# A change to a kernel

A Trainium2 kernel in raw Bass. Each change is traced through the code before it is run; then its result is given, and at the end why.

## The inputs

From the reference program:

~~~python
D_MODEL = 1024
BATCH = 1
SEQ = 256
DEPTH = 2
N_HEADS_A = 8
HEAD_DIM_A = 64
D_A = N_HEADS_A * HEAD_DIM_A
ATTN_PATTERNS = ((128, 1), (512, 4), (2048, 16))
ATTN_BLOCK = 128
NUM_BUCKETS = 32
MAX_DISTANCE = 2048
N_HEADS_M = 4
HEAD_DIM_M = 128
D_M = N_HEADS_M * HEAD_DIM_M
CONV_K = 4
MLSTM_CHUNK = 128
P_IN = 3 * D_A + 2 * D_M
D_FF = 2816
N_EXPERTS = 8
TOP_K = 2
D_FF_E = 3584
N_DENSE = (DEPTH + 1) // 2
N_MOE = DEPTH // 2
ALPHA = (2.0 * DEPTH) ** 0.25
BETA = (8.0 * DEPTH) ** -0.25
LN_EPS = 1e-5
CONV_CH = D_MODEL // 4
CONV_WIDTH = 31
MOBA_HEADS = 4
MOBA_HEAD_DIM = D_MODEL // 16
MOBA_WIDTH = MOBA_HEADS * MOBA_HEAD_DIM
MOBA_BLOCK = 256
MOBA_TOPK = 3
MOBA_Q_CHUNK = 64
GLA_HEADS = 4
GLA_WIDTH = D_MODEL // 2
GLA_DV = GLA_WIDTH // GLA_HEADS
GLA_DK = GLA_DV // 2
GLA_GATE_RANK = 16
GLA_TAU = 16.0
GLA_CHUNK = 32
MIX_WIDTH = CONV_CH + MOBA_WIDTH + GLA_WIDTH
FFN_CONV_WIDTH = 3
NORM_EPS = 1e-6
NEG_INF = -1e30
COL_A = 2 * CONV_CH
COL_B = 3 * MOBA_WIDTH
def setup_inputs(seed=0):
    out = dict(first_inputs(seed))
    for name, value in second_inputs(seed + 1).items():
        if name != "x":
            out[name + "_2"] = value
    return out
def setup_inputs(seed=0):
    import zlib
    import numpy as np
    out = dict(_drawn_inputs(seed))
    spreads = {}
    factors = {'b_gate': 8.0,
     'conv_b': 2.947,
     'm_norm_g': 6.485,
     'router_b': 7.921,
     'conv_b_2': 2.705,
     'conv_ln_b_2': 6.216,
     'gla_gate_b_2': 2.734,
     'ffn_conv_b_2': 3.057}
    for name, (base, spread) in spreads.items():
        noise = np.random.default_rng([zlib.crc32(name.encode()), seed]).standard_normal(out[name].shape)
        drawn = base * np.exp(spread * noise) if base else spread * noise
        out[name] = __import__('jax').numpy.asarray(drawn.astype(out[name].dtype))
    for name, factor in factors.items():
        out[name] = (out[name] * factor).astype(out[name].dtype)
    return out
~~~

## The kernel

This version passes the check below. Parts that the changes do not touch are left out, as marked.

~~~python
from contextlib import ExitStack
import numpy as np
import concourse.bass as bass
from concourse import mybir
ALU = mybir.AluOpType
ACT = mybir.ActivationFunctionType
F32 = mybir.dt.float32
F32R = mybir.dt.float32r
BF16 = mybir.dt.bfloat16
I32 = mybir.dt.int32
AX_X = mybir.AxisListType.X
P = 128
TT = 2
S = TT * P
D = 1024
KC = D // P
# ... lines 17 to 21 left out
HA, HDA = 8, 64
DA = HA * HDA
HM, HDM = 4, 128
DM = HM * HDM
# ... lines 26 to 31 left out
HB, HDB = 4, 64
# ... lines 33 to 38 left out
AHEAD = 2
# ... lines 40 to 44 left out
MOE_STEPS = D_FF_E // FFC
# ... lines 46 to 53 left out
SCATTER_STEP, PUT_STEP, DISPATCH_STEP = 2, 7, 9
QUARTERS = ((0, 0), (0, 1), (1, 0), (1, 1))
QUARTER_BANKS = (0, 1, 3, 0)
# ... lines 57 to 64 stand in the diff
NUM_BANK = (2, 6)
FROW = 32
ROWS1 = 40
CONV_B_COL, GATE_B_COL, GAIN_M_COL = 16, 20, 36
WO_UNITS = ((0, 256), (256, 256), (512, 256), (768, 128), (896, 128))
assert 10 + len(MERGE_UNITS) + len(WO_UNITS) == MIX1_UNITS
# ... lines 71 to 79 left out
def constants():
# ... lines 81 to 108 left out
    assert all(a.shape[1] == sum(g.values()) for a, g in zip(packed, GROUPS))
    return packed, onehot
class Count:
    def __init__(self, const, terms=()):
        self.const, self.terms = const, tuple(terms)
# ... lines 114 to 126 left out
    def turns(self, ring):
        assert all(k % ring == 0 for _, k in self.terms)
# ... lines 129 to 142 left out
def build(nc, A, out):
    ctx = ExitStack()
    with ctx:
        def sb(name, shape, dt=F32, scope=None):
            return (scope or ctx).enter_context(nc.sbuf_tensor(name, shape, dt))
        S_ = Signals(nc, ctx)
        bias_rows = nc.dram_tensor("bias_rows", (HA * BUCKET_W,), F32, kind="Internal").ap()
# ... lines 150 to 155 left out
        yA_hi = sb("yA_hi", [P, 4, S], F32R)
        yA_lo = sb("yA_lo", [P, 4, S], F32R)
        with ExitStack() as shared:
            wqk = sb("wqk", [P, 12, HDM], scope=shared)
# ... lines 160 to 162 left out
        stat = sb("stat", [P, 192])
        norm_gb = sb("norm_gb", [P, 2, D])
        K = {}
        def const_tile(name, group, scope=None):
            t = sb(name, [P, sum(group.values())], scope=scope)
# ... lines 168 to 174 left out
        with ExitStack() as b1:
            cst1 = const_tile("cst1", CONST1, b1)
            bias = sb("bias", [P, HA, S], scope=b1)
# ... lines 178 to 180 left out
            with ExitStack() as m1:
# ... lines 182 to 187 left out
                with ExitStack() as s:
                    wt0 = sb("wt0", [P, HM, S], scope=s)
                    wt1 = sb("wt1", [P, HM, P], scope=s)
                xmT = sb("xmT", [P, HM, CONV_K - 1 + S], scope=m1)
                xcT = sb("xcT", [P, HM, S], scope=m1)
                with ExitStack() as s:
                    pT1 = sb("pT1", [P, 2, 3, P], scope=s)
                    ht = sb("ht", [P, TT, HM, HDM], scope=s)
                qT = sb("qT", [P, HM, S], scope=m1)
                kT = sb("kT", [P, HM, S], scope=m1)
                with ExitStack() as s:
                    ga = sb("ga", [P, KC, S], scope=s)
                with ExitStack() as s:
                    bvec = sb("bvec", [HA, BUCKET_W], scope=s)
                    onehot_sb = sb("onehot_sb", [BUCKETS, BUCKET_W], scope=s)
                    relrow = sb("relrow", [BUCKETS, HA], scope=s)
                qmT = sb("qmT", [P, HM, S], scope=m1)
                kmT = sb("kmT", [P, HM, S], scope=m1)
                with ExitStack() as s:
                    gm = sb("gm", [P, KC, S], scope=s)
# ... lines 208 to 210 left out
                sc0 = sb("sc0", [P, HA, P], scope=m1)
                sc1 = sb("sc1", [P, HA, S], scope=m1)
                with ExitStack() as s:
                    vT = sb("vT_place", [P, HM, S], scope=s)
                zg = sb("zg", [P, TT, DM], scope=m1)
                vA = sb("vA", [P, TT, DM], scope=m1)
# ... lines 217 to 241 left out
        with ExitStack() as b2:
# ... lines 243 to 250 left out
            with ExitStack() as m2:
# ... lines 252 to 265 left out
                with ExitStack() as s:
                    qbT = sb("qbT", [P, 2, S], scope=s)
                    kbT = sb("kbT", [P, 2, S], scope=s)
                    vb = sb("vb", [P, TT, HB * HDB], scope=s)
                    sb0 = sb("sb0", [P, HB, P], scope=s)
                    sb1 = sb("sb1", [P, HB, S], scope=s)
                    pT2 = sb("pT2", [P, 2, 3, P], scope=s)
# ... lines 273 to 294 left out
        def bank(b, *shape):
            n = int(np.prod(shape))
            v = ps[:, b:b + -(-n // HALF), :].rearrange("p b n -> p (b n)")[:, 0:n]
            if len(shape) == 2:
                v = v.rearrange("p (a b) -> p a b", a=shape[0])
            if len(shape) == 3:
                v = v.rearrange("p (a b c) -> p a b c", a=shape[0], b=shape[1])
            return v
# ... lines 303 to 305 left out
        def _(sp):
            def load(u, src, width, passed=False):
# ... lines 308 to 311 left out
                dst = raw[:, slot, 0:width].rearrange("p (k n) -> p k n", k=src.shape[1])
                sp.dma_start(dst, src).then_inc(raw_landed[slot], 16)
# ... lines 314 to 343 left out
            def expert_step(item, e, before, j):
                _, at = moe_step(item, j)
# ... lines 346 to 364 left out
            with sp.Fori(0, 2) as L:
# ... lines 366 to 370 left out
                for m, (kind, c) in enumerate(MERGE_UNITS):
                    if kind in br:
                        load(u + (10 + m), columns(br[kind], HALF * c, HALF), UW)
                    else:
                        load(u + (10 + m), columns(w_gate, D * (kind == "gm") + 256 * c, 256), UW)
# ... lines 376 to 407 left out
        def _(pool):
# ... lines 409 to 414 left out
            pool.dma_start(bias_rows.rearrange("(h n) -> h n", h=HA), bvec[:]).then_inc(S_.bias_stored, 16)
            pool.wait_ge(S_.bias_stored, 16)
            pool.dma_start(shifted[:], bass.AP(tensor=bias_rows.tensor, offset=0, ap=[[1, P], [BUCKET_W, HA], [1, S]]))\
# ... lines 418 to 445 left out
            with pool.Fori(0, 2) as L:
# ... lines 447 to 452 left out
                p2 = lambda dst, src: pool.dma_start(dst, src).then_inc(S_.p2_loaded, 16)
# ... lines 454 to 463 left out
                p2(gain_b[:], over(A["moba_out_g_2"][L], HB * HDB))
# ... lines 465 to 469 left out
                def tap(k, dst):
                    for c in range(2):
                        pool.tensor_scalar(dst[:, c, :], avT[:, c, k:k + S], cols2[:, 2 * k + c:2 * k + c + 1], None, ALU.mult)
# ... lines 473 to 483 left out
        def _(pe):
            def unit_parts(u, k, n):
                pe.wait_ge(S_.lo_ready, u.value(plus=RAW + 1))
                slot = u.const % SPL
                return [w[:, slot, 0:k * n].rearrange("p (k n) -> p k n", k=k) for w in (w_hi, w_lo)]
            def product(out, lhs, rhs, first, last):
# ... lines 490 to 502 stand in the diff
                for t in range(TT):
                    for k, c in enumerate(chunks):
                        m = product(outs[t], [v[:, t * P:(t + 1) * P] for v in c], [v[:, k, :] for v in w],
# ... lines 506 to 508 left out
            yA_chunks = [(yA_hi[:, k, :], yA_lo[:, k, :]) for k in range(4)]
            yM_chunks = [(yM_hi[:, k, :], yM_lo[:, k, :]) for k in range(4)]
            def transpose_x(src, count):
                for b in range(4):
                    o = bank(4 + b, 2, TT, P)
                    for c in range(2):
                        for t in range(TT):
                            m = pe.transpose(o[:, c, t, :], src[:, t, (2 * b + c) * P:(2 * b + c + 1) * P], ident)
# ... lines 517 to 525 left out
            def feed_forward(u, steps, count, hh, hl, sig):
                def up(at, b):
                    project_T(at, b)
# ... lines 529 to 550 left out
                        down(at + 2, q, j + -1)
                for j in range(2 * pairs + 1, steps):
                    at = u + (2 + STEP * (j - 1))
# ... lines 554 to 561 stand in the diff
                    if h >= 2:
                        pe.wait_ge(s_ready, L * heads + (h - 1))
                    pe.transpose(o[:, 0, :], sc[0][:, h, :], ident)
                    pe.transpose(o[:, 1, :], sc[1][:, h, 0:P], ident)
                    pe.transpose(o[:, 2, :], sc[1][:, h, P:S], ident).then_inc(s_psum, 1)
                def values(h):
                    pe.wait_ge(s_ready, L * heads + (h + 1))
                    b, cols = pT[:, h % 2], slice(h * w, (h + 1) * w)
                    o0, o1 = [ps[:, b_, cols] for b_ in out_bank]
# ... lines 571 to 582 stand in the diff
                    for c in range(2):
                        for t in range(TT):
                            m = pe.transpose(o[:, c, t, :], src(t, 2 * b + c), ident)
                    m.then_inc(done, 1)
            def mixer1(L, u):
                def bank_free(g):
                    if g >= 2:
                        pe.wait_ge(S_.proj1_out, L * OUT1 + (g - 1))
                def T(n):
                    bank_free(n)
                    project_T(u + n, n % 2)
                def tok(n):
                    bank_free(n)
                    project_tok(u + n, [bank(n % 2, TT, 256)[:, t, :] for t in range(TT)], x_chunks, 256)
                def values():
                    pe.wait_ge(S_.p1_loaded, L * 96 + 96)
                    pe.sem_inc(S_.pe_passed, 1)
                    pe.wait_ge(S_.proj1_out, L * OUT1 + 2)
                    for h in range(HM):
                        pe.matmul(bank(2, HM, S)[:, h, :], wqk[:, 8 + h, :], xmT[:, h, CONV_K - 1:], start=True, stop=True)
                    for t in range(TT):
                        for h in range(HM):
                            at = CONV_K - 1 + t * P
                            m = pe.matmul(ps[:, 4 + t, h * P:(h + 1) * P], xmT[:, h, at:at + P], wqk[:, 8 + h, :],
                                          start=True, stop=True)
                    m.then_inc(S_.v_m_psum, 1)
                def relative_bias():
# ... lines 610 to 613 left out
                    for h in range(HA):
                        m = pe.matmul(bank(4, HA, S)[:, h, :], K["flip"], shifted[:, h, :], start=True, stop=True)
# ... lines 616 to 625 left out
                def gates():
                    pe.wait_ge(S_.qk_m_ready, L + 1)
                    for c in range(12):
                        m = pe.matmul(ps[0:FROW + 4, 6, 0:S], w_if[:, c, :], (qmT, kmT, vT)[c // 4][:, c % 4, :],
# ... lines 630 to 636 left out
                def early_scores():
                    pe.wait_ge(S_.proj1_out, L * OUT1 + 6)
                    for h in range(HA):
# ... lines 640 to 644 left out
                def late_scores():
                    pe.wait_ge(S_.scores1_in, L * 3 + 2)
# ... lines 647 to 653 left out
                def decay_columns():
# ... lines 655 to 661 left out
                    for h in range(HM):
                        m = pe.matmul(bank(6, HM, S)[:, h, :], ident[0:HM, h:h + 1].to_broadcast([HM, P]), rowu[:],
                                      start=True, stop=True)
                    m.then_inc(S_.mu_psum, 1)
                def mlstm_scores():
                    pe.wait_ge(S_.wt_ready, L + 1)
                    pe.wait_ge(S_.pT1_ready, L * HA + HA)
                    for h in range(HM):
                        pe.matmul(bank(6, HM, S)[:, h, :], kmT[:, h, 0:P], qmT[:, h, :], start=True, stop=True)
                    for h in range(HM):
                        m = pe.matmul(ps[:, 3, h * P:(h + 1) * P], kmT[:, h, P:S], qmT[:, h, P:S], start=True, stop=True)
                    m.then_inc(S_.sT_psum, 1)
                def numerators():
                    pe.wait_ge(S_.sT_ready, L + 1)
                    E1 = HDM + 1
                    for t in range(TT):
                        for h in range(HM):
                            o = ps[:, NUM_BANK[t] + h // 2, (h % 2) * E1:(h % 2 + 1) * E1]
                            m = pe.matmul(o, wt0[:, h, t * P:(t + 1) * P], vme[:, 0, h, :], start=True, stop=t == 0)
                            if t:
                                m = pe.matmul(o, wt1[:, h, :], vme[:, 1, h, :], start=False, stop=True)
# ... lines 683 to 699 left out
                values()
# ... lines 701 to 709 left out
                tok(6)
                early_scores()
                input_rows()
                tok(7)
# ... lines 714 to 733 stand in the diff
                    if kind in ("ga", "gm"):
                        bank_free(g)
                        project_T(at, g % 2)
                        g += 1
                    else:
                        if (kind, c) == ("m", 0):
                            pe.wait_ge(S_.yT_lo_ready, L * 4 + 4)
                        if (kind, c) == ("m", 1):
                            pe.wait_ge(S_.gated_ready, L + 1)
                        branch(at, yA_chunks if kind == "a" else yM_chunks, BRANCH_BANK[kind, c])
                for n, (c0, w) in enumerate(WO_UNITS):
                    o = [ps[:, 2 * t + c0 // HALF, c0 % HALF:c0 % HALF + w] for t in range(TT)]
                    if n:
                        project_tok(u + (22 + n), o, x_chunks, w)
                        continue
# ... lines 749 to 872 left out
            def mixer2(L, u):
                pe.wait_ge(S_.xn_ready, L * 2 + 6)
                transpose_x(xn, L * 8 + 28)
                def bank_free(n):
                    if n >= 4:
                        pe.wait_ge(S_.proj2_out, L * 11 + (n - 3))
                def tok(n):
                    bank_free(n)
                    project_tok(u + n, [bank(n % 4, TT, 256)[:, t, :] for t in range(TT)], x_chunks, 256)
                def T(n):
                    bank_free(n)
                    project_T(u + n, n % 4)
# ... lines 885 to 898 left out
                tok(4)
# ... lines 900 to 905 left out
                for h in range(HB):
# ... lines 907 to 910 left out
                for h in range(HB):
# ... lines 912 to 918 left out
                T(6)
                tok(7)
                tok(8)
# ... lines 922 to 928 stand in the diff
                    for c in range(2):
                        m = pe.transpose(ps[:, 0, (2 * t + c) * P:(2 * t + c + 1) * P], kdT[:, c, t * P:(t + 1) * P], ident)
                m.then_inc(S_.kd_psum, 1)
# ... lines 932 to 938 left out
                pe.wait_ge(S_.pT2_ready, L * HB + HB)
# ... lines 940 to 995 left out
            pe.matmul(ps[0:HA, 0, 0:BUCKET_W], relrow[:], onehot_sb[:], start=True, stop=True).then_inc(S_.bvec_psum, 1)
# ... lines 997 to 1015 left out
        def _(act):
            def split(u, width=UW):
                act.wait_ge(raw_landed[u.const % RAW], u.turns(RAW).value(16, 16))
                act.wait_ge(S_.unit_used, u.value(plus=1))
                act.activation(w_hi[:, u.const % SPL, 0:width], raw[:, u.const % RAW, 0:width], ACT.Copy)\
                   .then_inc(S_.hi_ready, 1)
            def split_next(u):
                for n in range(AHEAD):
# ... lines 1024 to 1026 left out
            def x_parts(count):
                for b in range(4):
                    act.wait_ge(S_.xT_psum, count + b + 1)
                    act.activation(xT_hi[:, 2 * b:2 * b + 2, :], bank(4 + b, 2, S), ACT.Copy).then_inc(S_.xT_hi_ready, 1)
            def y_parts(first, dst, psum, count, done):
                for b in range(2):
                    act.wait_ge(psum, count + b + 1)
                    act.activation(dst[:, 2 * b:2 * b + 2, :], bank(first + b, 2, S), ACT.Copy).then_inc(done, 1)
# ... lines 1035 to 1037 left out
            def feed_forward(u, steps, count, hh, sig, gated):
                def step(j, at, odd, dyn, first):
# ... lines 1040 to 1044 left out
                    act.activation(hh[:, odd], sig["h"][:, odd].rearrange("p (c n) -> p c n", c=2), ACT.Copy)\
# ... lines 1046 to 1058 left out
            def conv2(at, odd, dyn, after):
                act.wait_ge(S_.h2_ready, dyn.value(plus=1))
                used(at)
                act.activation(u_a[:, odd, :, 2:], bank(4 + 2 * odd, 2, S), ACT.Copy).then_inc(S_.ua_ready, 1)
                split(after)
                used(at + 1)
                act.activation(u_g[:, odd, :, 2:], bank(5 + 2 * odd, 2, S), ACT.Copy).then_inc(S_.ug_ready, 1)
# ... lines 1066 to 1074 stand in the diff
                    out(n, xmT[:, 2 * n:2 * n + 2, CONV_K - 1:], bank(n, 2, S))
                act.wait_ge(S_.p1_cols_psum, L + 1)
                act.activation(cols1[:], ps[:, 7, 0:ROWS1], ACT.Copy).then_inc(S_.p1_cols_ready, 1)
# ... lines 1078 to 1080 left out
                act.activation(vT[:], bank(2, HM, S), ACT.Copy)
                for t in range(TT):
                    m = act.activation(vme[:, t, :, 0:HDM], bank(4 + t, HM, HDM), ACT.Copy)
# ... lines 1084 to 1087 left out
                for c in range(4):
                    m = act.activation(xcT[:, c, :], xcT[:, c, :], ACT.Silu, bias=cols1[:, CONV_B_COL + c:CONV_B_COL + c + 1])
# ... lines 1090 to 1094 left out
                act.activation(qmT[:], bank(2, HM, S), ACT.Copy)
                act.activation(kmT[:], bank(4, HM, S), ACT.Copy).then_inc(S_.qk_m_ready, 1)
# ... lines 1097 to 1099 left out
                act.activation(rowx[:], ps[0:FROW + 4, 6, 0:S], ACT.Identity, bias=b_if[:])
# ... lines 1101 to 1103 left out
                act.activation(rowe[:], rowe[:], ACT.Exp, scale=-1.0)
                act.drain()
                act.activation(rowe[:], rowe[:], ACT.Ln, bias=1.0).then_inc(S_.f_ln, 1)
                split(u + 9)
                out(6, vA[:, :, 0:256], bank(0, TT, 256))
                act.wait_ge(S_.smax1, L * 2 + 1)
                for h in range(HA):
                    m = act.activation(sc0[:, h, :], sc0[:, h, :], ACT.Exp, bias=stat[:, 160 + h:161 + h])
                m.then_inc(S_.expd1, 1)
                split(u + 10)
                out(7, vA[:, :, 256:512], bank(1, TT, 256))
                act.wait_ge(S_.am_psum, L + 1)
                act.activation(stat[:, 16:24], ps[:, 2, 0:8], ACT.Copy)
                act.activation(stat[:, 24:32], ps[:, 2, 8:16], ACT.Exp, scale=-1.0).then_inc(S_.am_ready, 1)
                act.wait_ge(S_.smax1, L * 2 + 2)
                for h in range(HA):
                    m = act.activation(sc1[:, h, :], sc1[:, h, :], ACT.Exp, bias=stat[:, 168 + h:169 + h])
                m.then_inc(S_.expd1, 1)
                act.drain()
                act.wait_ge(S_.wt_in, L + 1)
                for h in range(HM):
                    act.activation(wt0[:, h, P:S], bank(6, HM, S)[:, h, P:S], ACT.Exp, bias=stat[:, 16 + h:17 + h], scale=-1.0)
                for h in range(HM):
                    act.activation(wt0[:, h, 0:P], wt0[:, h, 0:P], ACT.Exp, bias=stat[:, 16 + h:17 + h])
# ... lines 1128 to 1151 stand in the diff
                                               scale=cols1[:, GAIN_M_COL + c_:GAIN_M_COL + c_ + 1])
                            if c_ % 2:
                                m.then_inc(S_.yT_hi_ready, 1)
                    if kind in ("ga", "gm"):
                        used(u + (10 + m_))
                        v, b0 = (ga, GATE_B_COL) if kind == "ga" else (gm, GATE_B_COL + KC)
                        for i in range(2):
                            m = act.activation(v[:, 2 * c + i, :], bank(g % 2, 2, S)[:, i, :], ACT.Sigmoid,
# ... lines 1160 to 1165 stand in the diff
                for n, (c0, w) in enumerate(WO_UNITS):
                    k = n + AHEAD
                    split(u + (22 + k), KC * WO_UNITS[k][1] if k < len(WO_UNITS) else UW)
                layer_norm_root(L * 3 + 2)
                x_parts(L * 8 + 4)
            def layer_norm_root(count):
                square_root(S_.sqrt_in, S_.sqrt_out, count, stat[:, 120:122])
            def router():
                act.wait_ge(S_.rexp_in, 1)
                act.activation(rt[:, 0], rt[:, 0], ACT.Exp).then_inc(S_.rexp_out, 1)
            def experts(extra):
                def tokens(item):
                    act.wait_ge(S_.xg_psum, item.value(plus=1))
                    for b in range(2):
                        act.activation(xg_hi[:, 4 * b:4 * b + 4, :], bank(b, 4, P), ACT.Copy).then_inc(S_.xg_hi_ready, 1)
# ... lines 1181 to 1183 left out
                def hidden_part(n):
                    act.wait_ge(S_.heT_psum, n.value(plus=1))
                    act.activation(hT_hi[:, 0, 0, :], ps[:, 7, 0:S], ACT.Copy).then_inc(S_.heT_hi_ready, 1)
                def expert_out(last_unit):
                    used(last_unit)
                    act.activation(eo_hi[:], bank(4, D), ACT.Copy).then_inc(S_.eo_hi_ready, 1)
                def step(item, j, follows=True):
# ... lines 1191 to 1198 left out
                    if j == PUT_STEP + 1:
                        act.wait_ge(S_.put_psum, item.value(plus=1))
                        act.activation(put[:], bank(3, TT, P), ACT.Copy).then_inc(S_.put_ready, 1)
                def late(item, last):
                    for j in range(EARLY, MOE_STEPS):
                        step(item, j)
                    if not last:
                        _, at = moe_step(item, MOE_STEPS - 1)
                        used(at + 1)
                        tokens(item + 1)
                act.activation(stat[:, 5:6], ones[:, 0:1], ACT.Copy).then_inc(S_.silue_ready, 1)
                act.activation(stat[:, 7:8], ones[:, 0:1], ACT.Copy).then_inc(S_.put_ready, 1)
# ... lines 1211 to 1227 left out
            def mixer2(L, u):
                square_root(S_.sqrt2_in, S_.sqrt2_out, L * 5 + 1, stat[:, 120:122])
                x_parts(L * 8 + 16)
                def out(n):
                    split(u + (n + AHEAD))
                    used(u + n)
                out(0)
                act.activation(avT[:, :, CW - 1:], bank(0, 2, S), ACT.Copy).then_inc(S_.proj2_out, 1)
                out(1)
                act.activation(agT[:], bank(1, 2, S), ACT.Sigmoid).then_inc(S_.proj2_out, 1)
                act.wait_ge(S_.p2_cols_psum, L + 1)
                act.activation(cols2[:], ps[:, 7, 0:250], ACT.Copy).then_inc(S_.p2_cols_ready, 1)
                act.wait_ge(S_.g16_psum, L + 1)
                act.activation(gT[:], ps[0:16, 6, 0:S], ACT.Copy).then_inc(S_.g16_ready, 1)
                out(2)
                act.activation(qbT[:], bank(2, 2, S), ACT.Copy).then_inc(S_.proj2_out, 1)
                out(3)
                act.activation(kbT[:], bank(3, 2, S), ACT.Copy).then_inc(S_.proj2_out, 1)
                out(4)
                act.activation(vb[:], bank(0, TT, 256), ACT.Copy).then_inc(S_.proj2_out, 1)
                out(5)
                act.activation(qcT[:], bank(1, 2, S), ACT.Copy, scale=float(GDK) ** -0.5).then_inc(S_.proj2_out, 1)
                out(6)
                act.activation(kcT[:], bank(2, 2, S), ACT.Copy).then_inc(S_.proj2_out, 1)
                out(7)
                act.activation(vc[:, :, 0:256], bank(3, TT, 256), ACT.Copy).then_inc(S_.proj2_out, 1)
                act.wait_ge(S_.smax2, L + 1)
                act.activation(sb0[:], sb0[:], ACT.Exp)
                act.activation(sb1[:], sb1[:], ACT.Exp).then_inc(S_.expd2, 1)
# ... lines 1257 to 1259 left out
                act.activation(egT[:], egT[:], ACT.Exp, scale=-1.0)
                act.drain()
                act.activation(egT[:], egT[:], ACT.Ln, bias=1.0).then_inc(S_.gln_ready, 1)
                out(8)
                act.activation(vc[:, :, 256:512], bank(0, TT, 256), ACT.Copy).then_inc(S_.proj2_out, 1)
                act.wait_ge(S_.cum_ready, L + 1)
                act.activation(egT[:], cumT[:], ACT.Exp, scale=1.0 / TAU)
                act.activation(laT[:], cumT[:], ACT.Exp, scale=-1.0 / TAU)
                act.activation(dec[:], stat[:, 128:144].rearrange("p (c n) -> p c n", c=2), ACT.Exp, scale=1.0 / TAU)\
                   .then_inc(S_.gexp_ready, 1)
                act.wait_ge(S_.rest_ready, L + 1)
                act.activation(cumT[:], cumT[:], ACT.Exp, scale=1.0 / TAU).then_inc(S_.gexp_ready, 1)
# ... lines 1272 to 1275 left out
                for h in range(HB):
                    act.wait_ge(S_.pT2_psum, L * HB + (h + 1))
                    if h >= 2:
                        act.wait_ge(S_.pv2, L * HB + (h - 1))
                    act.activation(pT2[:, h % 2], bank(6 + h % 2, 3, P), ACT.Copy).then_inc(S_.pT2_ready, 1)
                square_root(S_.sqrt2_in, S_.sqrt2_out, L * 5 + 2, stat[:, 112:120])
                act.wait_ge(S_.yb_psum, L + 1)
                act.activation(yA_hi[:, 2:4, :], bank(6, 2, S), ACT.Copy).then_inc(S_.yT2_hi_ready, 1)
                act.wait_ge(S_.kd_psum, L + 1)
                act.activation(kd[:].rearrange("p t c n -> p (t c n)"), ps[:, 0, :], ACT.Copy).then_inc(S_.kd_ready, 1)
# ... lines 1286 to 1289 left out
                for c in range(2):
                    act.activation(cvT[:, c, :], cvT[:, c, :], ACT.Silu, scale=cols2[:, 64 + c:65 + c], bias=cols2[:, 66 + c:67 + c])
                act.drain()
                act.activation(yA_hi[:, 0:2, :], cvT[:], ACT.Copy).then_inc(S_.yT2_hi_ready, 1)
                act.wait_ge(S_.o_psum, L + 1)
                act.activation(rv[:], bank(5, 4, S), ACT.Square).then_inc(S_.osq_ready, 1)
                square_root(S_.sqrt2_in, S_.sqrt2_out, L * 5 + 4, stat[:, 96:104])
                for q in range(2):
                    act.wait_ge(S_.oc_ready, L * 2 + (q + 1))
                    act.activation(yM_hi[:, 2 * q:2 * q + 2, :], oc[:, 2 * q:2 * q + 2, :], ACT.Copy).then_inc(S_.yT2_hi_ready, 1)
                for n in range(4):
                    split(u + (11 + n + AHEAD))
# ... lines 1302 to 1304 left out
            act.activation(stat[:, 0:1], ones[:, 0:1], ACT.Copy).then_inc(S_.hi_ready, RAW)
            act.wait_ge(S_.bvec_psum, 1)
            act.activation(bvec[:], ps[0:HA, 0, 0:BUCKET_W], ACT.Copy).then_inc(S_.bvec_ready, 1)
# ... lines 1308 to 1331 left out
        def _(dve):
            def split(u, width=UW):
                dve.wait_ge(S_.hi_ready, u.value(plus=RAW + 1))
                dve.tensor_tensor(w_lo[:, u.const % SPL, 0:width], raw[:, u.const % RAW, 0:width],
                                  w_hi[:, u.const % SPL, 0:width].bitcast(F32), ALU.subtract).then_inc(S_.lo_ready, 1)
# ... lines 1337 to 1347 left out
            def y_parts(first, dst, hi, ready, count, done):
                for b in range(2):
                    dve.wait_ge(ready, count + b + 1)
                    dve.tensor_tensor(dst[:, 2 * b:2 * b + 2, :], bank(first + b, 2, S), hi[:, 2 * b:2 * b + 2, :].bitcast(F32),
                                      ALU.subtract).then_inc(done, 1)
            def col(a, n=1):
                return stat[:, a:a + n]
# ... lines 1355 to 1416 left out
            def less_max(sc, mx):
                dve.reduce_max(mx, sc, AX_X)
                dve.drain()
                return dve.tensor_tensor(sc, sc, spread(mx, 2, sc.shape[2]), ALU.subtract)
            def convolve1(L):
                dve.wait_ge(S_.proj1_out, L * OUT1 + 2)
                dve.wait_ge(S_.p1_cols_ready, L + 1)
                for k in range(CONV_K):
                    for c in range(HM):
                        src, w = xmT[:, c, k:k + S], cols1[:, 4 * k + c:4 * k + c + 1]
                        if k == 0:
                            m = dve.tensor_scalar(xcT[:, c, :], src, w, None, ALU.mult)
                        else:
                            m = dve.scalar_tensor_tensor(xcT[:, c, :], src, w, xcT[:, c, :], ALU.mult, ALU.add)
# ... lines 1431 to 1433 left out
            def mixer1(L, u):
                def biased(tile, heads, b, step):
                    dve.wait_ge(S_.scores1, L * 3 + step)
                    n, per = P * (tile + 1), len(heads) // 2
                    for q in range(2):
                        hs = slice(heads[0] + q, heads[-1] + 1, 2)
                        m = dve.scalar_tensor_tensor((sc0, sc1)[tile][:, hs, :], bank(b + q, per, n), HDA ** -0.5,
                                                     bias[:, hs, S - n:S], ALU.mult, ALU.add)
                    m.then_inc(S_.scores1_in, 1)
                def negative_max(sc, mx):
                    dve.drain()
                    dve.reduce_max(mx, sc, AX_X)
                    dve.drain()
                    dve.tensor_scalar(mx, mx, -1.0, None, ALU.mult).then_inc(S_.smax1, 1)
# ... lines 1448 to 1454 left out
                dve.memset(vme[:, :, :, HDM:], 1.0)
                split(u + 5)
                with dve.If(L == 0):
                    dve.wait_ge(S_.start_loaded, 32)
                    dve.wait_ge(S_.bias_psum, 1)
                    dve.tensor_tensor(bias[:], bank(4, HA, S), spread(K["winmask"], 1, HA), ALU.add).then_inc(S_.bias_done, 1)
# ... lines 1461 to 1474 left out
                dve.tensor_tensor_scan(rowu[:], unit, ps[0:HM, 6, S:2 * S], 0.0, ALU.mult, ALU.max)
                dve.drain()
                dve.tensor_tensor(rowm[:], rowx[0:HM, :], rowu[:], ALU.add).then_inc(S_.rows_ready, 1)
                negative_max(sc0[:], col(160, 8))
                split(u + 10)
                biased(1, range(4, 8), 4, 3)
                negative_max(sc1[:], col(168, 8))
                dve.wait_ge(S_.mu_psum, L + 1)
                mu = bank(6, HM, S)
                dve.scalar_tensor_tensor(wt0[:, :, 0:P], mu[:, :, 0:P], -1.0, spread(K["future"], 1, HM), ALU.mult, ALU.add)
                dve.scalar_tensor_tensor(wt1[:], mu[:, :, P:S], -1.0, spread(K["future"], 1, HM), ALU.mult, ALU.add)\
                   .then_inc(S_.wt_in, 1)
                split(u + 11)
# ... lines 1488 to 1508 stand in the diff
                num = [ps[:, NUM_BANK[t] + h // 2, (h % 2) * E1:(h % 2) * E1 + HDM] for t, h in pairs]
                for t in range(TT):
                    for b in range(2):
                        dve.tensor_copy(col(32 + 4 * t + 2 * b, 2), ps[:, NUM_BANK[t] + b, HDM:2 * E1:E1])
# ... lines 1513 to 1524 left out
                var = col(56, 16).rearrange("p (i two) -> p i two", two=2)[:, :, 1:2].rearrange("p i o -> p (i o)")
                dve.tensor_tensor(col(48, 8), col(40, 8), col(40, 8), ALU.mult)
                dve.drain()
# ... lines 1528 to 1534 stand in the diff
                dve.tensor_tensor(col(48, 8), col(48, 8), col(40, 8), ALU.mult)
                dve.drain()
# ... lines 1537 to 1543 stand in the diff
                    dve.wait_ge(S_.xT_hi_ready, L * 12 + 4 + b + 1)
                    q = slice(2 * b, 2 * b + 2)
                    dve.tensor_tensor(xT_lo[:, q, :], ga[:, q, :], xT_hi[:, q, :].bitcast(F32), ALU.subtract)\
# ... lines 1547 to 1555 stand in the diff
                                                         cols1[:, GAIN_M_COL + c_:GAIN_M_COL + c_ + 1],
                                                         yM_hi[:, c_, :].bitcast(F32), ALU.mult, ALU.subtract)
                            if c_ % 2:
                                m.then_inc(S_.yT_lo_ready, 1)
                    if kind == "a":
                        used(at)
                        q = slice(4 * c, 4 * c + 4)
                        m = dve.tensor_tensor(ga[:, q, :], ga[:, q, :], bank(BRANCH_BANK[kind, c], 4, S), ALU.mult)
                        if c:
                            m.then_inc(S_.gated_ready, 1)
                    if kind == "m":
                        for half in range(2):
# ... lines 1568 to 1573 left out
                            dve.tensor_tensor(gm[:, q, :], gm[:, q, :], bank(BRANCH_BANK[kind, c] + half, 2, S), ALU.mult)
                            dve.drain()
                            dve.tensor_tensor(ga[:, q, :], ga[:, q, :], gm[:, q, :], ALU.add).then_inc(S_.merged_ready, 1)
# ... lines 1577 to 1579 left out
                for n, (c0, w) in enumerate(WO_UNITS):
                    k = n + AHEAD
# ... lines 1582 to 1586 left out
            def router():
# ... lines 1588 to 1609 left out
                dve.memset(stat[:, 6:7], 0.0).then_inc(S_.chosen_ready, 1)
# ... lines 1611 to 1627 left out
                dve.tensor_scalar(extra_sb[:], stat[0:1, 102:103], float(P), 1.0, ALU.is_gt, ALU.mult).then_inc(S_.extra_ready, 1)
# ... lines 1629 to 1634 left out
            def experts(extra):
# ... lines 1636 to 1677 left out
                dve.memset(stat[:, 6:7], 0.0).then_inc(S_.eo_lo_ready, 1)
# ... lines 1679 to 1705 left out
            def mixer2(L, u):
# ... lines 1707 to 1743 left out
                less_max(sb1[:], col(164, 4)).then_inc(S_.smax2, 1)
# ... lines 1745 to 1749 left out
                for n in range(6, 11):
                    if n == 8:
# ... lines 1752 to 1757 left out
                        dve.memset(stat[:, 0:1], 0.0).then_inc(S_.prob2, 2)
# ... lines 1759 to 1779 left out
                dve.wait_ge(S_.pv2, L * HB + HB)
# ... lines 1781 to 1830 left out
                dve.tensor_tensor(yA_lo[:, 0:2, :], cvT[:], yA_hi[:, 0:2, :].bitcast(F32), ALU.subtract).then_inc(S_.yT2_lo_ready, 1)
# ... lines 1832 to 1890 left out
            dve.memset(stat[:, 1:2], 0.0).then_inc(S_.h1_ready, 2)
            dve.memset(stat[:, 2:3], 0.0).then_inc(S_.h2_ready, 2)
            dve.memset(stat[:, 3:4], 0.0).then_inc(S_.lo_ready, RAW)
            dve.memset(stat[:, 4:5], 0.0).then_inc(S_.xn_ready, 1)
# ... lines 1895 to 1938 left out
~~~

## The check

Each version is built for the chip and then run in the instruction-level simulator with its race detector on. The run must end, and the outputs must be finite and agree with the reference within bounds. A version can fail by a data race, a semaphore race, a deadlock, NaN or inf, wrong values, a read of memory that it has not written, or a refusal by the build. The simulator fills memory that was never written with NaN and refuses most reads of bytes that still belong to an earlier tile. The race detector takes semaphore waits and drains, with what follows from them, as order. Queue order serves between TensorE's matmuls and transposes, except in the row-tile case below; on another engine it does not order a compute instruction's write after an earlier compute instruction's read, whatever the distance. It also counts as data races, when nothing orders them, two engines on one PSUM bank and 32-partition quadrant, reads included; two matmuls from different row tiles of one tiling mode into one bank and quadrant; and two Pool instructions in which different Q7 cores both read or both write the same 16 partitions, the cores being counted from each operand's start partition. A wait on an engine's compute instruction covers its earlier compute instructions. Most reads of SBUF or PSUM bytes last written under another tensor's name are refused, padding included.

## Change 1, to the kernel above

~~~diff
--- before.py
+++ after.py
@@ -57,8 +57,7 @@
 def moe_step(item, j):
     n = item * MOE_STEPS + j
     return n, n * STEP + (MOE_UNIT0 - 1)
-MERGE_UNITS = (("ga", 0), ("ga", 1), ("ga", 2), ("ga", 3), ("gm", 0), ("gm", 1), ("a", 0), ("gm", 2), ("gm", 3), ("a", 1),
-               ("m", 0), ("m", 1))
+MERGE_UNITS = tuple((kind, c) for kind, n in (("ga", 4), ("gm", 4), ("a", 2), ("m", 2)) for c in range(n))
 BRANCH_BANK = {("a", 0): 2, ("a", 1): 6, ("m", 0): 4, ("m", 1): 6}
 GATES = sum(kind in ("ga", "gm") for kind, _ in MERGE_UNITS)
 OUT1 = 10 + GATES
@@ -490,13 +489,15 @@
                 pe.matmul(out, lhs[0], rhs[0], start=first, stop=False)
                 pe.matmul(out, lhs[0], rhs[1], start=False, stop=False)
                 return pe.matmul(out, lhs[1], rhs[0], start=False, stop=last)
-            def project_T(u, b, lhsT=None):
+            def project_T(u, b, between=None):
                 w = unit_parts(u, KC, 256)
                 o = bank(b, 2, S)
                 for c in range(2):
                     for k in range(KC):
                         m = product(o[:, c, :], [v[:, k, c * P:(c + 1) * P] for v in w],
                                     [v[:, k, :] for v in (xT_hi, xT_lo)], k == 0, k == KC - 1)
+                    if between and c == 0:
+                        between()
                 m.then_inc(S_.unit_used, 1)
             def project_tok(u, outs, chunks, n):
                 w = unit_parts(u, len(chunks), n)
@@ -554,8 +555,8 @@
                     step_up(j, at, j % 2, count + j)
                     down(at + 2, (j - 1) % 2, count + (j - 1))
                 down(u + (STEP * steps - 1), (steps - 1) % 2, count + (steps - 1))
-            def attention_out(L, heads, sc, pT, v, names, pT_bank=(6, 7), out_bank=(4, 5)):
-                s_prob, s_psum, s_ready, s_pv = names
+            def attention(L, heads, sc, pT, v, names, pT_bank, out_bank):
+                s_psum, s_ready, s_pv = names
                 w = 64
                 def blocks(h):
                     o = bank(pT_bank[h % 2], 3, P)
@@ -571,12 +572,14 @@
                     pe.matmul(o0, b[:, 0, :], v[:, 0, cols], start=True, stop=True)
                     pe.matmul(o1, b[:, 1, :], v[:, 0, cols], start=True, stop=False)
                     pe.matmul(o1, b[:, 2, :], v[:, 1, cols], start=False, stop=True).then_inc(s_pv, 1)
-                pe.wait_ge(s_prob, L * 2 + 2)
-                for h in range(heads):
-                    blocks(h)
-                    if h:
-                        values(h - 1)
-                values(heads - 1)
+                def next_pair(pair):
+                    if pair:
+                        values(2 * pair - 2)
+                        values(2 * pair - 1)
+                    if 2 * pair < heads:
+                        blocks(2 * pair)
+                        blocks(2 * pair + 1)
+                return blocks, values, next_pair
             def to_T(src, done, first):
                 for b in range(2):
                     o = bank(first + b, 2, TT, P)
@@ -714,20 +717,29 @@
                 late_scores()
                 decay_columns()
                 tok(8)
+                tok(9)
+                _, _, next_pair = attention(L, HA, (sc0, sc1), pT1, vA, (S_.pT1_psum, S_.pT1_ready, S_.pv1), (3, 4), (5, 2))
                 pe.wait_ge(S_.am_ready, L + 1)
                 pe.wait_ge(S_.scores1_in, L * 3 + 3)
-                attention_out(L, HA, (sc0, sc1), pT1, vA, (S_.expd1, S_.pT1_psum, S_.pT1_ready, S_.pv1), (3, 4), (5, 2))
-                tok(9)
+                pe.wait_ge(S_.expd1, L * 2 + 2)
+                next_pair(0)
+                for n in range(2):
+                    bank_free(10 + n)
+                    project_T(u + (10 + n), n, lambda: next_pair(2 * n + 1))
+                    next_pair(2 * n + 2)
                 mlstm_scores()
-                pe.wait_ge(S_.ya1_ready, L + 1)
                 ya = ht[:].rearrange("p t h e -> p t (h e)")
-                to_T(lambda t, c: ya[:, t, c * P:(c + 1) * P], S_.yT_psum, 4)
-                g = 10
+                g = 12
                 for m_, (kind, c) in enumerate(MERGE_UNITS):
                     at = u + (10 + m_)
-                    if m_ == 1:
+                    if m_ < 2:
+                        continue
+                    if m_ == 3:
+                        pe.wait_ge(S_.ya1_ready, L + 1)
+                        to_T(lambda t, c: ya[:, t, c * P:(c + 1) * P], S_.yT_psum, 4)
+                    if m_ == 4:
                         numerators()
-                    if m_ == 4:
+                    if m_ == 7:
                         pe.wait_ge(S_.ym_ready, L + 1)
                         pe.wait_ge(S_.yT_lo_ready, L * 4 + 2)
                         to_T(lambda t, c: ht[:, t, c, :], S_.yT_psum, 4)
@@ -922,7 +934,13 @@
                 T(9)
                 T(10)
                 pe.wait_ge(S_.glog_in, L + 1)
-                attention_out(L, HB, (sb0, sb1), pT2, vb, (S_.prob2, S_.pT2_psum, S_.pT2_ready, S_.pv2))
+                blocks, values, _ = attention(L, HB, (sb0, sb1), pT2, vb, (S_.pT2_psum, S_.pT2_ready, S_.pv2), (6, 7), (4, 5))
+                pe.wait_ge(S_.prob2, L * 2 + 2)
+                for h in range(HB):
+                    blocks(h)
+                    if h:
+                        values(h - 1)
+                values(HB - 1)
                 pe.wait_ge(S_.qkg_ready, L + 1)
                 pe.wait_ge(S_.proj2_out, L * 11 + 11)
                 for t in range(TT):
@@ -1066,9 +1084,9 @@
                 act.wait_ge(S_.ca_ready, dyn.value(plus=1))
                 act.activation(c_a[:, odd], c_a[:, odd], ACT.Silu).then_inc(S_.silu2_ready, 1)
             def mixer1(L, u):
-                def out(n, dst, src):
+                def out(n, dst, src, func=ACT.Copy):
                     used(u + n)
-                    act.activation(dst, src, ACT.Copy).then_inc(S_.proj1_out, 1)
+                    act.activation(dst, src, func).then_inc(S_.proj1_out, 1)
                 x_parts(L * 8)
                 for n in range(2):
                     split(u + (n + AHEAD))
@@ -1128,24 +1146,28 @@
                     m = act.activation(wt1[:, h, :], wt1[:, h, :], ACT.Exp, bias=stat[:, 20 + h:21 + h])
                 m.then_inc(S_.wt_ready, 1)
                 split(u + 11)
-                out(8, zg[:, :, 0:256], bank(0, TT, 256))
-                for h in range(HA):
-                    act.wait_ge(S_.pT1_psum, L * HA + (h + 1))
-                    if h >= 2:
-                        act.wait_ge(S_.pv1, L * HA + (h - 1))
-                    act.activation(pT1[:, h % 2], bank(3 + h % 2, 3, P), ACT.Copy).then_inc(S_.pT1_ready, 1)
+                out(8, zg[:, :, 0:256], bank(0, TT, 256), ACT.Sigmoid)
                 split(u + 12)
-                out(9, zg[:, :, 256:512], bank(1, TT, 256))
-                act.drain()
-                act.activation(zg[:], zg[:], ACT.Sigmoid).then_inc(S_.zg_ready, 1)
-                y_parts(4, yA_hi, S_.yT_psum, L * 4, S_.yT_hi_ready)
+                out(9, zg[:, :, 256:512], bank(1, TT, 256), ACT.Sigmoid)
+                def pT_pair(pair):
+                    for h in (2 * pair, 2 * pair + 1):
+                        act.wait_ge(S_.pT1_psum, L * HA + (h + 1))
+                        if h >= 2:
+                            act.wait_ge(S_.pv1, L * HA + (h - 1))
+                        act.activation(pT1[:, h % 2], bank(3 + h % 2, 3, P), ACT.Copy).then_inc(S_.pT1_ready, 1)
+                pT_pair(0)
+                pT_pair(1)
                 g = 10
                 for m_, (kind, c) in enumerate(MERGE_UNITS):
-                    if m_ and m_ + AHEAD >= 3:
+                    if m_:
                         split(u + (10 + m_ + AHEAD))
-                    if m_ == 2:
+                    if m_ == 1:
+                        pT_pair(3)
+                    if m_ == 3:
+                        y_parts(4, yA_hi, S_.yT_psum, L * 4, S_.yT_hi_ready)
+                    if m_ == 5:
                         square_root(S_.sqrt_in, S_.sqrt_out, L * 3 + 1, stat[:, 48:56])
-                    if m_ == 4:
+                    if m_ == 7:
                         for c_ in range(HM):
                             act.wait_ge(S_.yT_psum, L * 4 + 3 + c_ // 2)
                             m = act.activation(yM_hi[:, c_, :], bank(4, HM, S)[:, c_, :], ACT.Copy,
@@ -1160,6 +1182,8 @@
                                                bias=cols1[:, b0 + 2 * c + i:b0 + 2 * c + i + 1])
                         m.then_inc(S_.proj1_out, 1)
                         g += 1
+                    if m_ == 0:
+                        pT_pair(2)
                 for b in range(4):
                     act.wait_ge(S_.merged_ready, L * 4 + b + 1)
                     act.activation(xT_hi[:, 2 * b:2 * b + 2, :], ga[:, 2 * b:2 * b + 2, :], ACT.Copy).then_inc(S_.xT_hi_ready, 1)
@@ -1488,21 +1512,21 @@
                 for t, sc in enumerate((sc0, sc1)):
                     dve.wait_ge(S_.expd1, L * 2 + t + 1)
                     dve.reduce_sum(col(176 + 8 * t, 8), sc[:], AX_X)
-                dve.drain()
+                split(u + 12)
                 dve.reciprocal(col(176, 16), col(176, 16))
-                dve.drain()
+                split(u + 13)
                 dve.wait_ge(S_.pv1, L * HA + HA)
                 for t, b in enumerate((5, 2)):
                     m = dve.tensor_tensor(ht[:, t].rearrange("p h e -> p (h e)").rearrange("p (h e) -> p h e", h=HA),
                                           bank(b, HA, HDA), spread(col(176 + 8 * t, 8), 2, HDA), ALU.mult)
                 m.then_inc(S_.ya1_ready, 1)
-                split(u + 12)
                 dve.wait_ge(S_.sT_psum, L + 1)
                 dve.wait_ge(S_.wt_ready, L + 1)
                 dve.scalar_tensor_tensor(wt0[:], bank(6, HM, S), HDM ** -0.5, wt0[:], ALU.mult, ALU.mult)
                 dve.scalar_tensor_tensor(wt1[:], bank(3, HM, P), HDM ** -0.5, wt1[:], ALU.mult, ALU.mult).then_inc(S_.sT_ready, 1)
+                split(u + 14)
                 y_parts(4, yA_lo, yA_hi, S_.yT_hi_ready, L * 4, S_.yT_lo_ready)
-                split(u + 13)
+                split(u + 15)
                 dve.wait_ge(S_.num_psum, L + 1)
                 E1 = HDM + 1
                 pairs = [(t, h) for t in range(TT) for h in range(HM)]
@@ -1528,7 +1552,7 @@
                 dve.tensor_tensor(col(48, 8), col(48, 8), var, ALU.mult)
                 dve.drain()
                 dve.tensor_scalar(col(48, 8), col(48, 8), LN_EPS, None, ALU.add).then_inc(S_.sqrt_in, 1)
-                split(u + 14)
+                split(u + 16)
                 dve.wait_ge(S_.sqrt_out, L * 3 + 1)
                 dve.reciprocal(col(48, 8), col(48, 8))
                 dve.drain()
@@ -1537,7 +1561,7 @@
                 for i, (t, h) in enumerate(pairs):
                     dve.tensor_scalar(ht[:, t, h, :], num[i], col(56 + 2 * i), col(48 + i), ALU.subtract, ALU.mult)
                 dve.drain()
-                dve.wait_ge(S_.zg_ready, L + 1)
+                dve.wait_ge(S_.proj1_out, L * OUT1 + 10)
                 dve.tensor_tensor(ht[:].rearrange("p t h e -> p t (h e)"), ht[:].rearrange("p t h e -> p t (h e)"), zg[:], ALU.mult)\
                    .then_inc(S_.ym_ready, 1)
                 def low(b):
@@ -1547,9 +1571,9 @@
                        .then_inc(S_.xT_lo_ready, 1)
                 for m_, (kind, c) in enumerate(MERGE_UNITS):
                     at = u + (10 + m_)
-                    if m_ + AHEAD >= 5:
+                    if m_ + AHEAD >= 7:
                         split(at + AHEAD)
-                    if m_ == 4:
+                    if m_ == 7:
                         for c_ in range(HM):
                             dve.wait_ge(S_.yT_hi_ready, L * 4 + 3 + c_ // 2)
                             m = dve.scalar_tensor_tensor(yM_lo[:, c_, :], bank(4, HM, S)[:, c_, :],
~~~

### Trace

1. Hunks in diff order.
 - `MERGE_UNITS` becomes ga0-3, gm0-3, a0-1, m0-1 (units 10 to 21). `GATES` stays 8 and `OUT1` 18.
 - `project_T` takes `between`, called after c == 0.
 - `attention_out` becomes `attention`, returning `blocks`, `values` and `next_pair`.
 - PE mixer1: tok(9) moves up. Units 10 and 11 are interleaved with the head pairs, before `mlstm_scores()`. `to_T` moves to m_ 3, numerators to m_ 4 and the yM transpose to m_ 7. `g` starts at 12.
 - PE mixer2: the same head loop is written out.
 - ACT: zg gets Sigmoid in `out`. The pT1 copies come in pairs, with pair 2 after gate unit 10 and pair 3 inside m_ 1.
 - DVE: two drains go, splits 12 to 16 are re-placed, `zg_ready` is replaced by `proj1_out` 10, and the loop thresholds become 7.

2. Unit order and loop indices. PE runs units 10 and 11 by hand (banks 0 and 1), then the loop skips m_ < 2 and continues with unit 12 and g = 12 in bank 0. ACT starts at g = 10 and handles units 10, 11, 12 in banks 0, 1, 0. SP loads in `MERGE_UNITS` order. ACT splits 13 at m_ 1, and 14 at m_ 2. DVE splits 12 to 16 by hand, then m_ 5 gives 17. Each split index occurs once.

3. Does the interleaving break an accumulation in bank 0 or 1? `between()` runs after k == KC - 1 with c == 0, so that group has stopped. The transposes go to banks 3 and 4 and the values to 5 and 2. The c == 1 half starts with its own start flag. The lambda reads `n` in the same trip, giving pairs 1 and 3. No clash here.

4. Can the first pairs deadlock (L = 0)? PE `next_pair(0)` does blocks 0 and 1. bank_free(10) wants `proj1_out` 9, which out(8) supplies. Inside unit 10, values 0 and 1 want `pT1_ready` 1 and 2 from pT_pair(0), then blocks 2 and 3. After unit 10, values 2 and 3 use pT_pair(1), then blocks 4 and 5. bank_free(11) wants 10, from out(9). Inside unit 11, values 4 and 5 want pT_pair(2). ACT reaches that after `used(u + 10)`, already met, and then blocks 6 and 7 follow. Values 6 and 7 want pT_pair(3), which comes after ACT's split 13. The size of `SPL` is left out; with two slots that split would need unit 11 used, and this is posted before `next_pair(4)`. The printed waits form no cycle.

5. Later trips. PE unit 12 needs DVE split 12, reached after `expd1` 2. DVE's ya1 product needs split 13 and `pv1` 8, both reachable. At m_ 3 PE waits `ya1_ready`, then transposes into banks 4 and 5. At m_ 4 numerators wait `sT_ready`, issued by DVE before its split 14. ACT's y_parts at m_ 3 precedes DVE's wait for `yT_hi_ready`. At m_ 5 ACT takes the square root, while DVE posts `sqrt_in` before split 16, whose ACT half was at m_ 4. At m_ 7 PE waits `ym_ready`, and bank_free(17) wants 16, from ACT's m_ 5. Progress holds on these lines.

6. zg: the Sigmoid now reads PSUM and writes zg directly. DVE's `proj1_out` wait for L * 18 + 10 covers out(8) and out(9). This closes.

7. Removed DVE drains: `reduce_sum(col(176...))`, split 12, in-place `reciprocal`, split 13, then the ya1 product reads col(176, 16). Do the waits in between order these? The `hi_ready` increments for 12 and 13 do not follow from the reduce_sum and the reciprocal respectively, and `pv1` 8 does not follow from the reciprocal either. Only one intervening large Vector instruction stands between each pair. The Trainium skill's Vector page says a same-engine read-after-write needs a semaphore, though it reports that one intervening DVE op removed the stale read in measurement. The check's text rules out queue order for a write after a read, and these are reads after writes. This stays a possible race, not a certain one.

8. Moved writes: ACT's gate at m_ 0 writes `ga[:, 0:2]`. Whose bytes are these? The allocation order is kT, then `with ExitStack() as s: ga = sb("ga", [P, KC, S], scope=s)`, which is closed. Then comes a scope with bvec, onehot_sb and relrow, also closed, then `qmT` and `kmT` in m1. With scoped space returned, ga (8 * 256 * 4 = 8192 bytes per partition) starts where qmT starts. qmT is 4096 bytes and kmT 4096, so `ga[:, 0:4]` is qmT and `ga[:, 4:8]` is kmT.

9. Who still needs qmT? `mlstm_scores` reads `kmT[:, h, 0:P]` and `qmT[:, h, :]`. Before the change it stood ahead of unit 10 on PE, so ACT's gate write behind `used(u + 10)` came after those reads. Now unit 10 is issued first.

10. Is there a line that holds the ga write back? ACT at m_ 0 runs `used(u + 10)`, then Sigmoid into `v[:, 2 * c + i, :]` with v = ga, i = 0 and 1. Only after that come pT_pair(2), split 13 and pT_pair(3). PE's `mlstm_scores` waits `pT1_ready` L * 8 + 8, which is posted by pT_pair(3). The write of ga[:, 0:2] is therefore ordered before the read of qmT[:, 0, :] on every schedule. The first score matmul finds gate values written under the name ga. qmT's writer `act.activation(qmT[:], bank(2, HM, S), ACT.Copy)` ran far earlier and does not run again before it.

11. Unit 11's gate writes `ga[:, 2:4]` after pT_pair(3), while PE may be reading qmT[:, 2] and [:, 3]; nothing printed orders them. That is a race as well, but on later heads than the h = 0 read.

12. Other aliases. pT1 and ht lie over qT and kT. pT1's first copy follows `pT1_psum`, behind the late scores on PE. ht is written after `pv1` 8, also later. gm's first write is unit 14, behind numerators and `ya1_ready`, so sc0 and sc1 are dead; some tensors in that area are left out.

13. Weighing. The certain fault is the overwritten qmT: the first matmul of `mlstm_scores` in the first pass reads bytes last written as ga, which the simulator refuses. Competing are the missing drains on col(176), earlier in time but only possibly reported, and the ga[:, 2:4] race. The forecast is a refused read of another tile's data, with a data race as the main alternative.

Verdict before the run: it reads memory that it has not written, or goes out of bounds (chance of passing: 4 in 100).

### Result

The version failed with a data race.

~~~text
RaceCondition: Single-core race (core 0)
READ(stat) without proper synchronization with prior op WRITE(stat) which is DVE instruction #59, but this READ is only synchronized with DVE instructions through #57.
Prior Instruction I-8967 : DVE TensorReduce wait:S[expd1]>=R[DVE_tmp_8964] out=[dt.float32@stat_set+176:[[192, 128], [1, 8]]] in=[dt.float32@sc0_set:[[1024, 128], [128, 8], [1, 128]]] op=AluOpType.add axis=AxisListType.X 
Current Instruction I-8976 : DVE Reciprocal out=[dt.float32@stat_set+176:[[192, 128], [1, 16]]] in=[dt.float32@stat_set+176:[[192, 128], [1, 16]]] 
~~~

## Trying a fix

Step 7 found it: Reciprocal I-8976 reads `stat` columns 176 to 191 while ordered only through DVE #57, but the TensorReduce is #59. The later product needs a drain too. Steps 9 to 11's `ga` writes over `qmT` also need PE's score reads finished.

~~~diff
--- before.py
+++ after.py
@@ -1158,10 +1158,11 @@
                 pT_pair(0)
                 pT_pair(1)
+                pT_pair(2)
+                pT_pair(3)
+                act.wait_ge(S_.sT_psum, L + 1)
                 g = 10
                 for m_, (kind, c) in enumerate(MERGE_UNITS):
                     if m_:
                         split(u + (10 + m_ + AHEAD))
-                    if m_ == 1:
-                        pT_pair(3)
                     if m_ == 3:
                         y_parts(4, yA_hi, S_.yT_psum, L * 4, S_.yT_hi_ready)
@@ -1183,6 +1184,4 @@
                         m.then_inc(S_.proj1_out, 1)
                         g += 1
-                    if m_ == 0:
-                        pT_pair(2)
                 for b in range(4):
                     act.wait_ge(S_.merged_ready, L * 4 + b + 1)
@@ -1514,6 +1513,8 @@
                     dve.reduce_sum(col(176 + 8 * t, 8), sc[:], AX_X)
                 split(u + 12)
+                dve.drain()
                 dve.reciprocal(col(176, 16), col(176, 16))
                 split(u + 13)
+                dve.drain()
                 dve.wait_ge(S_.pv1, L * HA + HA)
                 for t, b in enumerate((5, 2)):
~~~

The two drains order reduction, reciprocal and product. All `pT1` copies now precede the gates, and `sT_psum` holds every `ga` write behind the reads of `qmT` and `kmT`. PE reaches `mlstm_scores` with only `proj1_out` 9 and 10, from `out(8)` and `out(9)`, so the new wait closes no cycle in the printed lines. Split 13 comes later, but only unit 13 and `ya1_ready` need it. Left-out slot waits and aliases remain the risk. Chance of passing: 80 in 100.

The patched version passed the check.

The pass confirms that the two drains close the race and that the moved copies and the `sT_psum` wait deadlock nothing; no run tested either part alone or on a chip. It cures the fault, giving up unit 10's Sigmoid between the head pairs. "only unit 13 and `ya1_ready` need it" is false: DVE posts `sT_ready` after split 13 too. "with only `proj1_out` 9 and 10" omits `lo_ready` for units 10 and 11, `wt_ready`, `pT1_ready`, `am_ready`, `scores1_in` and `expd1`.

## Why change 1 failed

The deciding rule is the check's: waits and drains, with what follows from them, are order, and intervening instructions are not. The removed `dve.drain()` lines gave that order before the change.

Harm on a chip is unclear. The Trainium skill's Vector page calls a same-engine read after write unsafe, yet reports that one intervening Vector instruction removed the stale read. That is a measurement, not a guarantee.

The trace in hindsight. Step 7 found the exact place and then graded it "a possible race, not a certain one". It let the chip measurement about one intervening instruction soften a check that accepts only waits and drains. It had already established that `hi_ready` and `pv1` do not cover the sums or the reciprocal, which settled the matter for this check. Its count of one intervening instruction for each pair is also wrong for the `sc0` sum: the `sc1` sum and split 12 both stand before the reciprocal.

Step 13 then ranked it below the `qmT` finding, though it conceded that it came earlier. The reciprocal needs only split 12 of the moved splits, whose ACT half precedes `pT_pair(0)`. The refused read needs `pT1_ready` at L * 8 + 8, posted by `pT_pair(3)`.

Steps 8 to 10 are likely right about a second fault, but no run showed it, since the one try mended both places together.

To carry over. When a Vector drain between a write and a later read of the same bytes is replaced by other work, ask whether another drain stands between them, or a wait whose increment follows from that write. An intervening instruction does not count as order for this check, and a gap found that way should be ranked by when its read is reached.
